# A change to a kernel

A Trainium2 kernel in Tile. Each change is traced through the code before it is run; then its result is given, and at the end why.

## The inputs

From the reference program:

~~~python
D_MODEL = 1024
BATCH = 1
SEQ = 256
DEPTH = 1
CHUNK = 64
D_MIX = D_MODEL
N_GROUPS = 4
GROUP_W = D_MIX // N_GROUPS
HEAD_DIM = 64
FOX_HEADS = GROUP_W // HEAD_DIM
FOX_DH = HEAD_DIM
Q_BLOCK = 128
FOX_BIAS_INIT = 2.0
GDN_HEADS = GROUP_W // HEAD_DIM
GDN_DK = HEAD_DIM
GDN_DV = HEAD_DIM
GDN_CONV = 4
HG_HEADS = GROUP_W // HEAD_DIM
HG_DK = HEAD_DIM
HG_DV = HEAD_DIM
HG_KW = HG_HEADS * HG_DK
GLA_HEADS = GROUP_W // HEAD_DIM
GLA_DV = HEAD_DIM
GLA_DK = HEAD_DIM // 2
GLA_KW = GLA_HEADS * GLA_DK
GLA_RANK = 16
GLA_NORM = 16.0
LA_BLOCK = 16
D_FF = ((8 * D_MODEL // 3 + 255) // 256) * 256
FFN_CONV = 3
EPS = 1e-6
IN_SIZES = (
    3 * GROUP_W, FOX_HEADS,
    3 * GROUP_W, GDN_HEADS, GDN_HEADS, GROUP_W,
    HG_KW, HG_KW, GROUP_W, GROUP_W,
    2 * GLA_KW, GROUP_W, GLA_RANK, GROUP_W,
)
IN_COLS = sum(IN_SIZES)
DEPTH_2 = 2
N_A_LAYERS = DEPTH_2 // 2
N_B_LAYERS = DEPTH_2 - N_A_LAYERS
CONV_WIDTH = 3
N_HEADS = 8
HEAD_DIM_2 = D_MODEL // (2 * N_HEADS)
def setup_inputs(seed=0):
    out = dict(first_inputs(seed))
    for name, value in second_inputs(seed + 1).items():
        if name != "x":
            out[name + "_2"] = value
    return out
def setup_inputs(seed=0):
    import zlib
    import numpy as np
    out = dict(_drawn_inputs(seed))
    spreads = {}
    factors = {'fox_b_f': 67.952, 'gla_b_gk': 3.324, 'ffn_conv_b': 2.87, 'g_pre_ple_2': 4.64}
    for name, (base, spread) in spreads.items():
        noise = np.random.default_rng([zlib.crc32(name.encode()), seed]).standard_normal(out[name].shape)
        drawn = base * np.exp(spread * noise) if base else spread * noise
        out[name] = jnp.asarray(drawn.astype(out[name].dtype))
    for name, factor in factors.items():
        out[name] = (out[name] * factor).astype(out[name].dtype)
    return out
~~~

## The kernel

This version passes the check below. Parts that the changes do not touch are left out, as marked.

~~~python
import math
from contextlib import ExitStack
import numpy as np
import concourse.bass as bass
import concourse.tile as tile
from concourse import mybir
F32 = mybir.dt.float32
F32R = mybir.dt.float32r
I32 = mybir.dt.int32
AF = mybir.ActivationFunctionType
ALU = mybir.AluOpType
PSUM = bass.MemoryType.PSUM
P = 128
T = 256
# ... lines 15 to 20 left out
UW = 1024
# ... lines 22 to 24 left out
def in_col_tiles():
    o = {}
    off = 0
    for name, n in (("fq", 256), ("fk", 256), ("fv", 256), ("ff", 4), ("dq", 256), ("dk", 256),
                    ("dv", 256), ("db", 4), ("da", 4), ("dz", 256), ("hq", 256), ("hf", 256),
                    ("hi", 256), ("hg", 256), ("lq", 128), ("lk", 128), ("lv", 256), ("lgk", 16),
# ... lines 31 to 41 left out
PAR, NPAR = _layout([
# ... lines 43 to 46 left out
    ("fqn", 1), ("fkn", 1), ("fon", 1), ("don", 1), ("hon", 1), ("lon", 1),
# ... lines 48 to 51 left out
CON, NCON = _layout([
    ("ident", 128), ("bones", 128), ("fmask", 256), ("umask", 128),
# ... lines 54 to 57 left out
def build_consts():
# ... lines 59 to 66 left out
    put("ident", np.eye(P))
# ... lines 68 to 75 left out
    for n in (128, 32, 8):
        put(f"rs{n}", np.broadcast_to((t % n != 0)[None, :], (P, T)))
# ... lines 78 to 110 left out
class Stream:
# ... lines 112 to 122 left out
    def emit_unit(self):
        nc, u = self.nc, self.emitted
        while len(self.raws) <= u:
# ... lines 126 to 128 left out
        hi = self.hip.tile([P, UW], F32R, name=f"whi{u}", tag="whi")
        lo = self.lop.tile([P, UW], F32R, name=f"wlo{u}", tag="wlo")
        for a in range(0, valid, UW // 2):
            b = min(valid, a + UW // 2)
            nc.scalar.copy(hi[:, a:b], r[:, a:b])
        nc.vector.tensor_tensor(out=lo[:, :valid], in0=r[:, :valid], in1=hi[:, :valid].bitcast(F32),
                                op=ALU.subtract)
        self.units[u] = (hi, lo)
        self.emitted += 1
    def block(self, name, k, m, n=1):
        pos = len(self.order)
        u, o = divmod(pos * P, UW)
        while self.emitted < min(self.nu, u + self.ahead + 1):
# ... lines 142 to 145 left out
        hi, lo = self.units[u]
        return hi[:, o:o + P * n], lo[:, o:o + P * n]
class Net:
    def __init__(self, ctx, tc, xin, wst, par, con, con2, pin, lam, out, dbg=None):
# ... lines 150 to 162 left out
        self.con_t = cp.tile([P, NCON], F32, name="con")
# ... lines 164 to 175 left out
        nc.gpsimd.dma_start(self.con_t, con)
# ... lines 177 to 187 left out
    def con(self, name, i=0, n=None):
        o, w = CON[name]
        n = w if n is None else n
        return self.con_t[:, o + i:o + i + n]
# ... lines 192 to 197 left out
    def act(self, out, in_, func, **k):
        b = k.get("bias", 0.0)
        if isinstance(b, (int, float)) and b != 0.0:
            k["bias"] = self.bias(b)[:in_.shape[0]] if in_.shape[0] != P else self.bias(b)
        return self.nc.scalar.activation(out=out, in_=in_, func=func, **k)
    def tt(self, out, a, b, op):
        return self.nc.vector.tensor_tensor(out=out, in0=a, in1=b, op=op)
# ... lines 205 to 210 left out
    def mm(self, out, lhsT, rhs, start=True, stop=True):
        return self.nc.tensor.matmul(out, lhsT, rhs, start=start, stop=stop)
    def bank(self, tag, shape=(P, 2, T)):
        self.bank_i += 1
        return self.pp.tile(list(shape), F32, name=f"{tag}{self.bank_i}", tag=tag)
# ... lines 216 to 220 left out
    def mark(self, name):
        self.last = name
        if self.dbg is not None and "marks" in self.dbg:
            self.dbg["marks"].append((self.nc.next_id(), name))
# ... lines 225 to 229 left out
        if self.dbg is not None and name in self.dbg:
# ... lines 231 to 236 left out
    def gemm(self, name, banks, groups, xh, xl, kouter, K=KD, k0=0, klast=None):
        self.mark('gemm '+name)
        klast = K - 1 if klast is None else klast
        if kouter:
            for k in range(K):
                for ps, g in zip(banks, groups):
                    for j, m in enumerate(g):
                        self.mm3(ps[:, j], self.st.block(name, k, m), xh[:, k], xl[:, k],
                                 k == 0 and j == 0, k == K - 1 and j == len(g) - 1)
        else:
            for ps, g in zip(banks, groups):
                for j, m in enumerate(g):
                    for k in range(K):
                        self.mm3(ps[:, j], self.st.block(name, k, m), xh[:, k], xl[:, k], k == 0, k == K - 1)
    def gemm_tok(self, name, ps, m, xh, xl):
        self.mark('gemm_tok '+name)
        for k in range(KD):
            self.gemm_tok_k(name, ps, m, xh, xl, k)
    def gemm_tok_k(self, name, ps, m, xh, xl, k):
        wh, wl = self.st.block(name, k, m, 2)
        for b in range(2):
            c = slice(b * P, b * P + P)
            o = ps[:, b]
# ... lines 260 to 262 left out
    def split(self, hi, lo, src):
        self.nc.scalar.copy(hi, src)
        self.tt(lo, src, hi.bitcast(F32), ALU.subtract)
    def split_gain(self, gname, xh=None, xl=None):
        self.mark('split_gain ')
        xh = self.xh if xh is None else xh
        xl = self.xl if xl is None else xl
        for k in range(KD):
            self.split_gain_k(gname, k, xh, xl)
    def split_gain_k(self, gname, k, xh, xl):
        g = self.par(gname, k)
        self.act(xh[:, k], self.x[:, k], AF.Identity, scale=g)
        self.stt(xl[:, k], self.x[:, k], g, xh[:, k].bitcast(F32), ALU.mult, ALU.subtract)
    def rstd(self, rp, name, tp=None, tag="sq", tag0=None):
        self.mark('rstd ')
        nc = self.nc
        tp = rp if tp is None else tp
        kw = {} if tp is not rp else {"bufs": 2}
        acc = tp.tile([P, 2, T], F32, name=f"sacc_{name}", tag="sacc" if tp is rp else tag, **({} if tp is not rp else {"bufs": 1}))
        for j in range(4):
            if j == 0:
                self.act(acc, self.x[:, 0:2], AF.Square)
            else:
                sq = tp.tile([P, 2, T], F32, name=f"sq_{name}{j}", tag=tag, **kw)
                self.act(sq, self.x[:, 2 * j:2 * j + 2], AF.Square)
                self.tt(acc, acc, sq, ALU.add)
        a1 = tp.tile([P, T], F32, name=f"sa_{name}", tag=tag, **kw)
        self.tt(a1, acc[:, 0], acc[:, 1], ALU.add)
        ss = self.ring() if tag0 is None else self.bank(tag0)
        self.mm(ss[:, 0], self.ones, a1)
        return self.rsqrt(rp, ss[:, 0], [P, T], 1.0 / D, name)
    def rsqrt(self, rp, src, shape, scale, name, tag="rs", bufs=1, mul=None):
        r = rp.tile(shape, F32, name=f"r_{name}", tag=tag, bufs=bufs)
        self.act(r, src, AF.Ln, scale=scale, bias=EPS)
        self.act(r, r, AF.Exp, scale=-0.5)
        return r
    def two(self, r, n=2):
        return r.rearrange("p (a t) -> p a t", a=1).to_broadcast([P, n, T])
    def silu_inplace(self, tp, x, shape, name, tag):
        e = tp.tile(shape, F32, name=f"e_{name}", tag=tag)
        self.act(e, x, AF.Exp, scale=-1.0)
        self.ts(e, e, 1.0e18, ALU.min, 1.0, ALU.add)
        self.act(e, e, AF.Ln)
        self.act(e, e, AF.Exp, scale=-1.0)
        self.tt(x, x, e, ALU.mult)
    def mixers(self):
        tc = self.tc
        with ExitStack() as es:
            pool = lambda name, bufs: es.enter_context(tc.tile_pool(name=name, bufs=bufs))
            self.mx = pool("mx", 1)
            self.gp = pool("gp", 2)
            self.hp = pool("hp", 3)
            self.mh, self.ml = self.xh, self.xl
            self.in_proj()
            acc = self.bankacc()
            self.gemm_korder("w_out", acc, self.mh, self.ml, (0, 1, 4, 5, 6, 7, 2, 3))
            return acc
    def gemm_korder(self, name, acc, xh, xl, ks):
        self.mark("korder " + name)
        for i, k in enumerate(ks):
            for m in range(8):
                self.mm3(acc[m // 2][:, m % 2], self.st.block(name, k, m), xh[:, k], xl[:, k],
                         i == 0 and m % 2 == 0, i == len(ks) - 1 and m % 2 == 1)
# ... lines 326 to 332 stand in the diff
        for k in range(KD):
            self.split_gain_k("norm1", k, xh, xl)
# ... lines 335 to 345 stand in the diff
        nc.vector.tensor_copy(rcol, rc[:, 0:2])
        mq = mx.tile([P, 2, T], F32, name="mq")
        self.tt(mq[:, 0], bs[0][:, 0], rs, ALU.mult)
        self.stt(mq[:, 1], bs[0][:, 1], 32.0 ** -0.5, rs, ALU.mult, ALU.mult)
        self.misc(mq[:, 0])
        uu = [self.gdn_u(bs[i], nm) for i, nm in ((1, "k"), (2, "q"), (3, "v"))]
        threads = {"g": self.gdn(*uu)}
        res = {}
        def fm_step(nm, cols=(0, 1), scale=None, dst=None):
            b = self.bank("A")
            self.gemm(nm, [b], [cols], xh, xl, False)
            self.mark("evac " + nm)
            d = mx.tile([P, len(cols), T], F32, name=f"s_{nm}") if dst is None else dst
            self.tt(d, b[:, 0:len(cols)], self.two(rs, len(cols)), ALU.mult)
            res[nm] = d
        def tok_step(nm):
            b = self.bank("A")
            self.gemm_tok(nm, b, 0, xh, xl)
            v = self.x[:, 6:8] if nm == "fv" else mx.tile([P, 2, T], F32, name=f"v_{nm}")
            for j in range(2):
                self.act(v[:, j], b[:, j], AF.Copy, scale=rcol[:, j:j + 1])
# ... lines 367 to 388 stand in the diff
            self.zg[kt] = res[nm]
        for nm, kt in (("hg", 4), ("lg", 6), ("dz", 2)):
            steps.append(lambda nm=nm, kt=kt: gate(nm, kt))
        lab = {}
        rate = {"g": 6, "h": 6, "f": 5}
        def advance():
            for key in list(threads):
                for _ in range(rate[key]):
                    try:
                        if key in lab:
                            self.mark(lab[key])
                        next(threads[key])
                        lab[key] = self.last
                    except StopIteration:
                        del threads[key]
                        break
        for st in steps:
            st()
            advance()
        while threads:
            advance()
        for kt in (4, 6, 2):
            self.finish(kt)
        nc.sync.dma_start(self.x, self.xin)
    def finish(self, kt, gated=True):
        self.mark(f"finish{kt}")
        o = self.on[kt]
        if gated:
            self.tt(o, o, self.zg[kt], ALU.mult)
        self.split(self.mh[:, kt:kt + 2], self.ml[:, kt:kt + 2], o)
    def headnorm(self, bank, gname, kt, tp):
        self.mark("headnorm " + gname)
        gp = self.gp
        sq = gp.tile([P, 2, T], F32, name=f"hn{kt}", tag="t" + tp)
        self.act(sq, bank, AF.Square)
        yield
        ms = self.bank(tp)
        self.mm(ms, self.con("bones"), sq)
# ... lines 427 to 433 stand in the diff
        self.on[kt] = o
        yield
    def misc(self, m):
        self.mark("misc ")
        mx, gp = self.mx, self.gp
        w = gp.tile([P, T], F32, name="mw", tag="t1", bufs=2)
        self.ts(w, m, self.par("mbias"), ALU.add, self.con("sgn"), ALU.mult)
        a = gp.tile([P, T], F32, name="ma", tag="t1", bufs=2)
        self.act(a, w, AF.Abs)
        self.act(a, a, AF.Exp, scale=-1.0)
        self.act(a, a, AF.Ln, bias=1.0)
        self.stt(a, w, 0.0, a, ALU.max, ALU.add)
        sc = mx.tile([P, 1], F32, name="msc")
        self.act(sc, self.par("alog"), AF.Exp)
        self.ts(sc, sc, -1.0, ALU.mult)
        self.ts(a, a, sc, ALU.mult)
# ... lines 450 to 457 stand in the diff
        self.tt(u[:, :, 3:], bank, self.rsb, ALU.mult)
        return u
    def gdn_conv(self, u, t0, nm):
        self.mark("gdn_conv " + nm)
        v = self.gp.tile([P, 2, T], F32, name=f"dc{nm}", tag=f"dc{nm}", bufs=1)
        w = lambda h, j: self.par("dconv", 4 * (t0 + h) + j)
        for h in range(2):
            self.act(v[:, h], u[:, h, 3:], AF.Copy, scale=w(h, 3))
        for j in (2, 1, 0):
            for h in range(2):
                self.stt(v[:, h], u[:, h, j:j + T], w(h, j), v[:, h], ALU.mult, ALU.add)
        yield
        self.silu_inplace(self.gp, v, [P, 2, T], f"dc{nm}", "tg")
        yield
        return v
    def l2(self, x, name):
        gp = self.gp
        sq = gp.tile([P, 2, T], F32, name=f"l2{name}", tag="tg")
        self.act(sq, x, AF.Square)
        ms = self.bank("g")
        self.mm(ms, self.con("bones"), sq)
        yield
        r = self.rsqrt(gp, ms, [P, 2, T], 1.0, f"l2{name}", tag="tg", bufs=2)
        yield
        return r
    def gdn(self, uk, uq, uv):
        nc, mx, gp = self.nc, self.mx, self.gp
        k = yield from self.gdn_conv(uk, 2, "k")
        self.mark("gdn a")
# ... lines 487 to 493 stand in the diff
        kq = mx.tile([P, 2, 2, T], F32, name="kq", tag="X4", bufs=2)
        rk = yield from self.l2(k, "k")
        self.tt(k, k, rk, ALU.mult)
        bb = self.bank("g")
        for t in range(2):
# ... lines 499 to 506 stand in the diff
        Dm = mx.tile([P, 4, 2, P], F32, name="Dm", tag="X4", bufs=2)
        eg = gp.tile([P, 4, P], F32, name="eg", tag="dcq", bufs=1)
        wc = mx.tile([P, 4], F32, name="wc")
        for hp in range(2):
            gb = self.bank("g")
            for j in range(2):
                self.mm(gb[:, j], self.con("sel", (2 * hp + j) * P, P)[0:4], self.C[0:4])
            for j in range(2):
                h = 2 * hp + j
                for b in range(2):
                    self.stt(Dm[:, h, b], gb[:, j, b * P:b * P + P], ng[:, b, h:h + 1], self.con("umask"),
                             ALU.add, ALU.min)
            self.act(Dm[:, 2 * hp:2 * hp + 2], Dm[:, 2 * hp:2 * hp + 2], AF.Exp)
            self.act(eg[:, 2 * hp:2 * hp + 2], gb[:, :, P:], AF.Exp)
            self.tt(wc[:, 2 * hp:2 * hp + 2], gb[:, :, P - 1], ng[:, 0, 2 * hp:2 * hp + 2], ALU.add)
            yield
        self.act(wc, wc, AF.Exp)
# ... lines 524 to 547 left out
        Nc = mx.tile([P, 2, 4, 32], F32, name="Nc")
        for b in range(2):
            for g in range(4):
                s = slice(32 * g, 32 * g + 32)
                nc.any.tensor_copy(Nc[s, b], UK[s, :, 2 * P * b + 32 * g:2 * P * b + 32 * g + 32])
        yield
        self.mark("gdn inv")
        V = {}
        def bmat(b, l):
            B = gp.tile([P, 4, 32], F32, name=f"Bm{b}{l}", tag=f"Bm{b}", bufs=2)
            msk = self.con("gm", 32 * l, 32).rearrange("p (a r) -> p a r", a=1).to_broadcast([P, 4, 32])
            self.tt(B, Nc[:, b], msk, ALU.mult)
            return B
        idm = self.con("i32").rearrange("p (a r) -> p a r", a=1).to_broadcast([P, 4, 32])
# ... lines 562 to 568 stand in the diff
                Bl[b] = bmat(b, l)
                L[b] = gp.tile([P, 4, 32], F32, name=f"L{b}{l}", tag=f"L{b}", bufs=1)
                nc.vector.transpose(out=L[b].rearrange("p a r -> p (a r)"), in_=V[b].rearrange("p a r -> p (a r)"))
            yield
            for b in range(2):
                pw = self.bank("g", (P, 4, 32))
                for h in range(4):
                    for g in range(4):
                        s = slice(32 * g, 32 * g + 32)
                        self.mm(pw[s, h], Bl[b][s, h], L[b][s, h])
                W[b] = gp.tile([P, 4, 32], F32, name=f"W{b}{l}", tag=f"W{b}", bufs=1)
                nc.scalar.copy(W[b], pw)
            yield
            for b in range(2):
                pv = self.bank("g", (P, 4, 32))
                for h in range(4):
                    for g in range(4):
                        s = slice(32 * g, 32 * g + 32)
                        self.mm(pv[s, h], W[b][s, h], V[b][s, h])
                vn = gp.tile([P, 4, 32], F32, name=f"V{b}{l}", tag=f"V{b}", bufs=2)
                self.tt(vn, V[b], pv, ALU.subtract)
                V[b] = vn
# ... lines 591 to 605 stand in the diff
        for b in range(2):
            if b == 1:
                px = self.bank("g", (P, 4, 64))
                for h in range(4):
                    self.mm(px[:, h], UK[:, h, P:2 * P], X[:, 0, h])
                self.tt(R[:, 1], R[:, 1], px, ALU.subtract)
                yield
            for i in range(4):
                s = slice(32 * i, 32 * i + 32)
                if i > 0:
                    pr = self.bank("g", (P, 4, 64))
                    for h in range(4):
                        self.mm(pr[s, h], UK[0:32 * i, h, 2 * P * b + 32 * i:2 * P * b + 32 * i + 32], X[0:32 * i, b, h])
                    self.tt(R[s, b], R[s, b], pr[s], ALU.subtract)
                px = self.bank("g", (P, 4, 64))
                for h in range(4):
                    self.mm(px[s, h], V[b][s, h], R[s, b, h])
                nc.scalar.copy(X[s, b], px[s])
                yield
                if b == 0:
                    qk_part(i)
                    yield
        ob = self.bank("g")
        for h in range(4):
            o = ob[64 * (h % 2):64 * (h % 2) + 64, h // 2]
            self.mm(o, X[:, 0, h], UQ[:, h, 0:2 * P], True, False)
            self.mm(o[:, P:], X[:, 1, h], UQ[:, h, 2 * P:], False, True)
# ... lines 633 to 644 stand in the diff
        head = (lambda e, j: 2 * j + e) if wide else (lambda e, j: 2 * e + j)
        hsl = (lambda e: slice(e, None, 2)) if wide else (lambda e: slice(2 * e, 2 * e + 2))
        AT = mx.tile([P, 4, 3 * P], F32, name=f"AT{pre}", tag="AT", bufs=4)
        nc.gpsimd.memset(AT, 0.0)
        acc = mx.tile([P, 2, 4, 32], F32, name=f"acc{pre}", tag="lacc", bufs=2)
        lows, mids = [], []
# ... lines 651 to 657 stand in the diff
            for e in range(2):
                pp = slice(64 * e, 64 * e + 64)
                for j in range(2):
# ... lines 661 to 667 stand in the diff
                    for b in range(2):
                        for g in range(4):
                            c = slice(b * P + 32 * g, b * P + 32 * g + 32)
                            self.mm(lows[e][32 * g:32 * g + 32, lv % 3, j, b], lhs[pp, j if wide else 0, c],
                                    rhs[pp, j, c])
        def low_take(l0):
            for j in range(l0, l0 + 3):
                msk = self.con("hm", 32 * j, 32)
                for e in range(2):
                    src = lows[e][:, j % 3].rearrange("p t b r -> p (t b) r")
                    if j == 0:
                        self.tt(acc[:, e], src, bc(msk, 4), ALU.mult)
                    else:
                        nc.vector.copy_predicated(acc[:, e], bc(msk.bitcast(I32), 4), src)
        for i, h in enumerate((128, 64, 32, 16, 8, 4, 2, 1)):
            if h in (128, 32, 8):
# ... lines 684 to 690 stand in the diff
                self.act(wf[:, :, 0], wf[:, :, 0], AF.Exp)
                self.act(wf[:, :, 1], gf[:, :, 1], AF.Exp)
            else:
                gff = g.rearrange("p t (n c) -> p (t n) c", c=2 * h)
                self.tt(W.rearrange("p t (n c) -> p (t n) c", c=2 * h), gff,
                        gff[:, :, h - 1:h].to_broadcast([P, nb, 2 * h]), ALU.subtract)
                self.act(wf[:, :, 0], wf[:, :, 0], AF.Exp, scale=-1.0)
                self.act(wf[:, :, 1], wf[:, :, 1], AF.Exp)
            yield
            if wide:
# ... lines 701 to 718 stand in the diff
            elif h == 32:
                for b in range(2):
                    for g2 in (0, 2):
                        c = b * P + 32 * g2
                        pairs(lambda e, j, l, r: self.mm(mids[e][32 * g2:32 * g2 + 32, j, b, 64:96], l, r), W, Wr,
                              slice(c, c + 32), slice(c + 32, c + 64))
                at4 = AT.rearrange("p h (b c) -> p h b c", c=P)
                for e in range(2):
                    nc.scalar.copy(at4[0:64, hsl(e), 0::2, 64:P], mids[e][0:64, :, :, 0:64])
                    for g2 in (0, 2):
                        s = slice(32 * g2, 32 * g2 + 32)
                        nc.any.tensor_copy(at4[s, hsl(e), 0::2, 32 * g2 + 32:32 * g2 + 64], mids[e][s, :, :, 64:96])
            else:
                lv = {16: 0, 8: 1, 4: 2, 2: 3, 1: 4}[h]
                low_mm(lv, W, Wr)
                if lv == 2:
                    yield
                    low_take(0)
            yield
        low_mm(5, k, q)
        yield
        low_take(3)
        yield
        order = "p (t e) r -> p e t r" if wide else "p (e t) r -> p e t r"
        for g in range(4):
            s = slice(32 * g, 32 * g + 32)
            for b in range(2):
                nc.any.tensor_copy(
# ... lines 747 to 759 stand in the diff
        lbp = self.par("hlb", 0, 2)
        lb = mx.tile([P, 2], F32, name="lb")
        sm = mx.tile([P, 2], F32, name="lbs")
        om = mx.tile([P, 2], F32, name="lbo")
        lo = mx.tile([P, 2], F32, name="lbl")
        self.tt(lb, lbp, lbp, ALU.subtract)
        self.act(lb, lb, AF.Exp)
        nc.vector.reciprocal(sm, lb)
        self.tt(sm, sm, lb, ALU.mult)
        self.tt(lb, sm, sm, ALU.subtract)
        self.ts(om, lb, -1.0, ALU.mult, 1.0, ALU.add)
        self.act(lo, om, AF.Ln)
        sh = [P, 2, T]
        e = gp.tile(sh, F32, name="hfe", tag="th")
        self.act(e, u, AF.Abs)
        self.act(e, e, AF.Exp, scale=-1.0)
        self.act(e, e, AF.Ln, bias=1.0)
        yield
        ls = mx.tile(sh, F32, name="hls")
        self.stt(ls, u, 0.0, e, ALU.min, ALU.subtract)
        self.tt(u, ls, u, ALU.subtract)
        yield
        for t in range(2):
            self.act(u[:, t], u[:, t], AF.Exp, bias=lo[:, t:t + 1])
        r = gp.tile(sh, F32, name="hfr", tag="th")
        self.ts(r, ls, -43.0, ALU.max)
        self.act(r, r, AF.Exp, scale=-1.0)
        for t in range(2):
            self.act(r[:, t], r[:, t], AF.Ln, scale=lb[:, t:t + 1], bias=om[:, t:t + 1])
        yield
        self.tt(ls, ls, r, ALU.add)
        q0 = gp.tile(sh, F32, name="hq0", tag="th")
        self.act(q0, q, AF.Exp, scale=-1.0)
        self.ts(q0, q0, 1.0e18, ALU.min, 1.0, ALU.add)
        self.act(q0, q0, AF.Ln)
# ... lines 795 to 805 stand in the diff
        yield
        e = gp.tile([P, T], F32, name="le", tag="t1", bufs=2)
        self.act(e, u, AF.Abs)
        self.act(e, e, AF.Exp, scale=-1.0)
        self.act(e, e, AF.Ln, bias=1.0)
        a = mx.tile([P, 1, T], F32, name="lla")
        self.stt(a[:, 0], u, 0.0, e, ALU.min, ALU.subtract)
        self.ts(a[:, 0], a[:, 0], 1.0 / 16.0, ALU.mult)
        yield
# ... lines 815 to 823 stand in the diff
        gq = mx.tile([P, 1], F32, name="fgq")
        self.ts(gq, self.par("fqn"), 0.125, ALU.mult)
        for x, g, nm in ((q, gq, "q"), (k, self.par("fkn"), "k")):
            sq = gp.tile([P, 2, T], F32, name=f"fx{nm}", tag="tf")
            self.act(sq, x, AF.Square)
            ms = self.bank("f")
            self.mm(ms, self.con("bones"), sq)
            yield
            r = self.rsqrt(gp, ms, [P, 2, T], 1.0 / 64, f"fx{nm}", tag="tf", bufs=2)
            self.stt(x, x, g, r, ALU.mult, ALU.mult)
            yield
        mxs = mx.tile([P, 4, 2], F32, name="fmx")
        sm = mx.tile([P, 4, 2], F32, name="fsm")
        PT = mx.tile([P, 4, 3 * P], F32, name="fPT", tag="AT", bufs=4)
        Pms = {}
        def soft(h):
            t, p0 = h // 2, 64 * (h % 2)
            pp = slice(p0, p0 + 64)
            ps = self.bank("f", (P, 3 * P))
            sel = self.con("sel", h * P, P)[64:128] if h % 2 else self.con("self", t * P, P)[0:64]
            cr = self.C[64:128] if h % 2 else self.C[0:64]
            self.mm(ps[:, P:], q[pp, t, P:], k[pp, t], True, False)
            self.mm(ps[:, P:], sel, cr, False, True)
            self.mm(ps[:, 0:P], q[pp, t, 0:P], k[pp, t, 0:P], True, False)
            self.mm(ps[:, 0:P], sel, cr[:, 0:P], False, True)
            yield
            Pm = Pms[h] = gp.tile([P, 3 * P], F32, name=f"fP{h}", tag="fP", bufs=2)
            for i, (c, msk) in enumerate(((slice(0, P), self.con("fmask", P, P)), (slice(P, 3 * P), self.con("fmask")))):
                dst = Pm[:, c]
                nc.vector.tensor_tensor_reduce(out=dst, in0=ps[:, c], in1=msk, scale=-1.0, scalar=3.0e38, op0=ALU.add,
                                               op1=ALU.min, accum_out=mxs[:, h, i:i + 1])
                self.act(dst, dst, AF.Exp, scale=-1.0, bias=mxs[:, h, i:i + 1], accum_out=sm[:, h, i:i + 1])
# ... lines 856 to 860 left out
        def turn(h):
            pt = self.bank("f", (P, 3, P))
            for j in range(3):
                nc.tensor.transpose(pt[:, j], Pms[h][:, j * P:j * P + P], self.con("ident"))
            nc.any.tensor_copy(PT[:, h], pt.rearrange("p a b -> p (a b)"))
        for h in range(4):
            yield from soft(h)
            turn(h)
            yield
        ob = self.bank("f")
        for h in range(4):
            o = ob[64 * (h % 2):64 * (h % 2) + 64, h // 2]
# ... lines 873 to 875 left out
        yield from self.headnorm(ob, "fon", 0, "f")
    def add_plain(self, acc, gname):
        self.mark('add_plain ')
        for j in range(4):
            self.tt(self.x[:, 2 * j:2 * j + 2], self.x[:, 2 * j:2 * j + 2], acc[j], ALU.add)
            for k in (2 * j, 2 * j + 1):
                self.split_gain_k(gname, k, self.xh, self.xl)
    def add_normed(self, rp, parts, gpost, gpres, name, filler=None, final=False):
        self.mark("add_normed " + name)
# ... lines 885 to 894 left out
        self.mark("add_normed2 " + name)
# ... lines 896 to 909 left out
    def ffn(self, name, cname, taps, bias, mid=None):
        self.mark('ffn '+name)
        nc, tc = self.nc, self.tc
        acc = None
        with ExitStack() as es:
            wk = es.enter_context(tc.tile_pool(name=f"wk_{name}", bufs=2))
# ... lines 916 to 920 left out
            def up_mm(i):
                self.mark(f"{name}_up{i}")
                ps = self.ring()
                for h in range(2):
                    for k in range(KD):
                        self.mm3(ps[:, h], self.st.block(name + "_up", k, h * NFF + i), self.xh[:, k],
                                 self.xl[:, k], k == 0, k == KD - 1)
                return ps
            def up_post(i, ps):
                self.mark(f"{name}_post{i}")
                u = U[i % 3]
                self.tt(u[:, :, 2:], ps, st["rsb"], ALU.mult)
# ... lines 933 to 951 left out
            def down(i):
                self.mark(f"{name}_down{i}")
# ... lines 954 to 957 left out
            st["rsb"] = self.two(self.rstd(wk, name))
            self.mark("ffn " + name)
            banks = [self.ring() for _ in range(NK)]
# ... lines 961 to 979 left out
    def shortconv(self):
        self.mark('shortconv ')
        nc, tc = self.nc, self.tc
        with ExitStack() as es:
            wk = es.enter_context(tc.tile_pool(name="wk_sc", bufs=2))
# ... lines 985 to 990 left out
            r = self.rstd(wk, "sc")
# ... lines 992 to 994 left out
            self.mark("shortconv")
            banks = [self.ring() for _ in range(3)]
            def post(j, b):
                gc, uu, gb = b
                p = wk.tile([P, 2, T], F32, name=f"scp{j}", tag="scp")
                self.tt(p, gc, st["r2"], ALU.mult)
# ... lines 1001 to 1009 left out
                self.tt(v, v, gb, ALU.mult)
# ... lines 1011 to 1027 left out
            for j in range(1, 4):
                b = []
                for c in (1, 2, 0):
                    ps = self.ring()
                    self.gemm("w_sc_in", [ps], [(8 * c + 2 * j, 8 * c + 2 * j + 1)], self.xh, self.xl, False)
                    b.append(ps)
# ... lines 1034 to 1037 left out
    def ple_proj(self, i, half):
        ph, pl = self.ph[i]
        banks = [self.ring() for _ in range(2)]
        g = [(4 * half, 4 * half + 1), (4 * half + 2, 4 * half + 3)]
        self.gemm(f"ple_proj{i}", banks, g, ph, pl, False, K=2)
        for b, (m, _) in zip(banks, g):
            self.nc.scalar.copy(self.pr[i][:, m:m + 2], b)
# ... lines 1045 to 1053 left out
    def ple(self, i, wk):
        pr = self.pr[i]
        y = []
        rs = self.rstd(wk, f"ple{i}")
        banks = [self.ring() for _ in range(2)]
        self.gemm(f"ple_gate{i}", banks, [(0, 1), (2, 3)], self.xh, self.xl, True)
        def post(k, n, ps):
            g = wk.tile([P, n, T], F32, name=f"pg{i}{k}", bufs=1)
            self.tt(g, ps[:, 0:n], self.two(rs, n), ALU.mult)
# ... lines 1063 to 1069 left out
        for m in ((4, 5), (6,), (7,)):
            ps = self.ring()
            self.gemm(f"ple_gate{i}", [ps], [m], self.xh, self.xl, False)
            post(m[0], len(m), ps)
        return y
    def bias_setup(self, bp, part):
# ... lines 1076 to 1078 left out
        self.mark("bias_anti")
# ... lines 1080 to 1084 left out
    def bias_tables(self, bp, tp):
        self.mark('bias_tables ')
        nc = self.nc
        ps = self.ring((P, 512))
# ... lines 1089 to 1091 left out
        self.mm(ps[0:8, 0:384], self.par("relb", 0, 8)[0:32], con2("onehot")[0:32])
        t = tp.tile([P, 384], F32, name="btab")
        self.tt(t[0:8], ps[0:8, 0:384], con2("brow")[0:8], ALU.add)
# ... lines 1095 to 1102 left out
        nc.scalar.dma_start(lam, self.lam_in.rearrange("(a b) c -> a b c", a=1).to_broadcast([P, 4, 64]))
# ... lines 1104 to 1107 left out
        self.act(s, s, AF.Exp)
# ... lines 1109 to 1113 left out
    def diff_attn(self, kvh, kvl):
        nc, tc = self.nc, self.tc
        with ExitStack() as es:
            wk = es.enter_context(tc.tile_pool(name="wk_da", bufs=2))
            vt = wk.tile([P, 2, 8, P], F32, name="vt", bufs=1)
# ... lines 1119 to 1122 left out
            def evac_qk(hp, pk, pq):
                for nm, ps, r in (("k", pk, "r"), ("q", pq, "r8")):
                    t = wk.tile([P, 2, T], F32, name=f"{nm}t{hp}", tag=nm + "t")
                    self.tt(t, ps, self.two(st[r]), ALU.mult)
                    for j in range(2):
                        qk[nm, 2 * hp + j] = t[:, j]
            def v_evac(c, ps):
                for b in range(2):
                    self.act(vt[:, b, 2 * c:2 * c + 2].rearrange("p a b -> p (a b)"), ps[:, b], AF.Copy,
                             scale=st["rcol"][:, b:b + 1])
                st["v"].add(c)
            def attn(h):
                q, k = qk["q", h], qk["k", h]
                self.mark(f"attn{h}")
                tag = "gh"[h % 2]
                sb = [self.bank(tag, (P, 3 * P)) for _ in range(2)]
# ... lines 1139 to 1147 left out
                for qb, cc, bias in cs:
                    for m in range(2):
# ... lines 1150 to 1152 left out
                        self.act(dst, dst, AF.Exp, scale=-1.0, bias=mx[:, qb, m:m + 1],
# ... lines 1154 to 1158 left out
                for qb, c, _ in cs:
# ... lines 1160 to 1163 left out
                for j in range(3):
                    nc.tensor.transpose(pt[:, j], at[:, j * P:j * P + P], self.con("ident"))
                aT = wk.tile([P, 3, P], F32, name=f"daT{h}", tag="daT")
                nc.scalar.copy(aT, pt)
                yield
                while h // 2 not in st["v"]:
                    yield
                po = self.bank("f", (P, 2, T))
                self.mm(po[:, 0], vt[:, 0, h], aT[:, 0:2].rearrange("p a b -> p (a b)"), True, False)
                self.mm(po[:, 0, P:], vt[:, 1, h], aT[:, 2], False, True)
# ... lines 1174 to 1184 left out
            r = self.rstd(wk, "da")
# ... lines 1186 to 1188 left out
            rc = self.ring((P, 512))
            for b in range(2):
                self.mm(rc[:, b:b + 1], r[:, b * P:b * P + P], self.con("ident", 0, 1))
            rcol = wk.tile([P, 2], F32, name="rcol2", bufs=1)
            nc.vector.tensor_copy(rcol, rc[:, 0:2])
            st["rcol"] = rcol
            self.mark("da_kouter")
# ... lines 1196 to 1205 left out
            threads = [attn(h) for h in range(2)]
            lab = {}
            def advance(n):
                for t in list(threads):
                    for _ in range(n):
                        try:
                            if id(t) in lab:
                                self.mark(lab[id(t)])
                            next(t)
                            lab[id(t)] = self.last
                        except StopIteration:
                            threads.remove(t)
                            break
            def v_step(c):
                self.mark(f"da_v{c}")
                ps = self.bank("A")
                self.gemm_tok("w_kv", ps, 8 + 2 * c, kvh, kvl)
                v_evac(c, ps)
            for hp in range(1, 4):
                self.mark(f"da_qk{hp}")
                pk, pq = self.bank("A"), self.bank("A")
                self.gemm("w_kv", [pk], [(2 * hp, 2 * hp + 1)], kvh, kvl, False)
                advance(3)
                self.mark(f"da_qk{hp}")
                self.gemm("w_q", [pq], [(2 * hp, 2 * hp + 1)], self.xh, self.xl, False)
                evac_qk(hp, pk, pq)
                advance(3)
                threads.append(attn(2 * hp))
                threads.append(attn(2 * hp + 1))
                v_step(hp)
                advance(3)
            while threads:
                advance(1)
            self.acc_tags, self.ring_tags = "AAgg", "hf"
# ... lines 1240 to 1242 left out
    def run(self):
# ... lines 1244 to 1270 left out
        for i in range(2):
            with ExitStack() as es:
                wk = es.enter_context(tc.tile_pool(name=f"wk_ple{i}", bufs=1))
# ... lines 1274 to 1292 left out
def pack_params(I):
# ... lines 1294 to 1305 left out
    for n, s in (("fqn", "fox_qn_g"), ("fkn", "fox_kn_g"), ("fon", "fox_on_g"), ("don", "gdn_on_g"),
                 ("hon", "hg_on_g"), ("lon", "gla_on_g")):
# ... lines 1308 to 1351 left out
    per = CW // P
# ... lines 1353 to 1355 left out
def build(nc, dbg_names=(), marks=None):
    def dram(name, shape, kind="ExternalInput"):
        return nc.dram_tensor(name, list(shape), F32, kind=kind).ap()
    args = [dram("xin", (P, KD, T)), dram("wst", (NCHUNK, P, CW)), dram("par", (P, NPAR)),
            dram("con", (P, NCON)), dram("con2", (P, NCON2)), dram("pin", (2, P, 2, T)), dram("lam", (4, 64)),
# ... lines 1361 to 1369 left out
def host_arrays(I, order):
    con, con2 = build_consts()
    return {"xin": fm(I["x"][0]), "wst": pack_weights(I, order), "par": pack_params(I), "con": con, "con2": con2,
            "pin": np.stack([fm(I["p_2"][i, 0]) for i in range(2)]),
            "lam": np.ascontiguousarray(I["diff_lambda_2"][0])}
def kernel(**inputs):
    import concourse.bacc as bacc
    from concourse.bass_utils import run_bass_kernel_spmd
    I = {k: np.asarray(v) for k, v in inputs.items()}
# ... lines 1379 to 1383 left out
~~~

## The check

Each version is built for the chip and then run in the instruction-level simulator with its race detector on. The run must end, and the outputs must be finite and agree with the reference within bounds. A version can fail by a data race, a semaphore race, a deadlock, NaN or inf, wrong values, a read of memory that it has not written, or a refusal by the build. The simulator fills memory that was never written with NaN and refuses most reads of bytes that still belong to an earlier tile. Tile gives a tile its slot at its first write; tiles of one tag take their slots in the order in which the code first writes them, while other ready work may be reordered; a deadlock over slots is found when the kernel is built.

## Change 1, to the kernel above

~~~diff
--- before.py
+++ after.py
@@ -326,7 +326,7 @@
     def in_proj(self):
         nc = self.nc
         xh, xl, mx, gp = self.xh, self.xl, self.mx, self.gp
-        bs = [self.bank(t) for t in "ffAA"]
+        bs = [self.bank(t) for t in "AAgh"]
         names = [("misc", 0), ("lq", 0), ("dk", 0), ("dk", 1), ("dq", 0), ("dq", 1), ("dv", 0), ("dv", 1)]
         self.mark("proj0")
         self.st.ahead = 0
@@ -335,11 +335,13 @@
             for j, (nm, m) in enumerate(names):
                 self.mm3(bs[j // 2][:, j % 2], self.st.block(nm, k, m), xh[:, k], xl[:, k],
                          k == 0 and j % 2 == 0, k == KD - 1 and j % 2 == 1)
+            if k == 5:
+                rs = self.rstd(mx, "n1", gp, "tg", "f")
+                self.mark("proj0")
         self.st.ahead = 3
-        rs = self.rstd(mx, "n1", gp, "tg", "g")
         rsb = self.two(rs)
         self.rs, self.rsb = rs, rsb
-        rc = self.bank("h", (P, 512))
+        rc = self.bank("f", (P, 512))
         for b in range(2):
             self.mm(rc[:, b:b + 1], rs[:, b * P:b * P + P], self.con("ident", 0, 1))
         rcol = mx.tile([P, 2], F32, name="rcol")
@@ -367,22 +369,22 @@
             res[nm] = v
         def start(which):
             if which == "h":
-                def hg():
-                    yield from self.hgrn(res["hf"], res["hq"], res["hi"])
+                threads["h"] = self.hgrn(res["hf"], res["hq"], res["hi"])
+            else:
+                def lf():
                     yield from self.gla(mq, res)
-                threads["h"] = hg()
-            else:
-                def fox():
+                    while "fv" not in res:
+                        yield
                     yield from self.fox(res["fq"], res["fk"], res["fv"])
                     self.finish(0, False)
                     yield
-                threads["f"] = fox()
-        fqk = mx.tile([P, 2, 2, T], F32, name="fqk", tag="X4", bufs=2)
+                threads["f"] = lf()
+        fqk = mx.tile([P, 2, 2, T], F32, name="fqk")
         self.zg = {}
-        steps = [lambda: fm_step("hf"), lambda: fm_step("hq"), lambda: tok_step("hi"), lambda: start("h"),
+        steps = [lambda: fm_step("lk", (0,)), lambda: tok_step("lv"), lambda: start("f"),
+                 lambda: fm_step("hf"), lambda: fm_step("hq"), lambda: tok_step("hi"), lambda: start("h"),
                  lambda: fm_step("fq", dst=fqk[:, 0]), lambda: fm_step("fk", dst=fqk[:, 1]),
-                 lambda: tok_step("fv"), lambda: start("f"),
-                 lambda: fm_step("lk", (0,)), lambda: tok_step("lv")]
+                 lambda: tok_step("fv")]
         def gate(nm, kt):
             fm_step(nm, dst=self.x[:, kt - 2:kt])
             self.silu_inplace(self.gp, res[nm], [P, 2, T], f"z{nm}", "tf")
@@ -427,7 +429,7 @@
         yield
         r = self.rsqrt(gp, ms, [P, 2, T], 1.0 / 64, f"hn{kt}", tag="t" + tp, bufs=2)
         yield
-        o = self.mx.tile([P, 2, T], F32, name=f"on{kt}", tag="on", bufs=4)
+        o = self.mx.tile([P, 2, T], F32, name=f"on{kt}", tag="on", bufs=3)
         self.stt(o, bank, self.par(gname), r, ALU.mult, ALU.mult)
         if not hasattr(self, "on"):
             self.on = {}
@@ -450,8 +452,8 @@
         self.C = mx.tile([P, T], F32, name="mC")
         self.nc.vector.tensor_tensor_scan(out=self.C, data0=self.con("rstm"), data1=a, initial=0.0,
                                           op0=ALU.mult, op1=ALU.add)
-        self.beta = mx.tile([P, T], F32, name="mbeta")
-        self.act(self.beta[32:36], a[32:36], AF.Exp)
+        self.act(self.C[32:36], a[32:36], AF.Exp)
+        self.beta = self.C
     def gdn_u(self, bank, nm):
         u = self.gp.tile([P, 2, T + 3], F32, name=f"du{nm}", tag="du", bufs=3)
         self.nc.gpsimd.memset(u[:, :, 0:3], 0.0)
@@ -487,7 +489,10 @@
         gc = self.bank("g", (P, 512))
         for b in range(2):
             self.mm(gc[:, 4 * b:4 * b + 4], self.C[0:4, b * P:b * P + P], self.con("ident", 0, 4)[0:4])
+            self.mm(gc[:, 8 + 4 * b:12 + 4 * b], self.beta[32:36, b * P:b * P + P], self.con("ident", 32, 4)[32:36])
         ng = mx.tile([P, 2, 4], F32, name="ng")
+        bcol = mx.tile([P, 8], F32, name="bcol")
+        nc.vector.tensor_copy(bcol, gc[:, 8:16])
         self.ts(ng, gc[:, 0:8].rearrange("p (b h) -> p b h", b=2), -1.0, ALU.mult)
         q = yield from self.gdn_conv(uq, 0, "q")
         self.mark("gdn b")
@@ -499,8 +504,6 @@
             self.mm(bb[:, t], self.con("selb", t * P, P)[32:36], self.beta[32:36])
         self.tt(kq[:, :, 0], k, bb, ALU.mult)
         yield
-        bs = gp.tile([P, 2, T], F32, name="bs", tag="tg")
-        nc.scalar.copy(bs, bb)
         rq = yield from self.l2(q, "q")
         self.stt(kq[:, :, 1], q, 0.125, rq, ALU.mult, ALU.mult)
         self.mark("gdn c")
@@ -562,7 +565,6 @@
         for b in range(2):
             V[b] = gp.tile([P, 4, 32], F32, name=f"V{b}0", tag=f"V{b}", bufs=2)
             self.tt(V[b], idm, bmat(b, 0), ALU.subtract)
-        R = mx.tile([P, 2, 4, 64], F32, name="dR")
         for l in range(1, 5):
             L, Bl, W = {}, {}, {}
             for b in range(2):
@@ -591,15 +593,15 @@
             yield
             if l == 1:
                 v = yield from self.gdn_conv(uv, 4, "v")
-                self.tt(v, v, bs, ALU.mult)
-                yield
             elif l == 2:
+                R = gp.tile([P, 2, 4, 64], F32, name="dR", tag="du", bufs=3)
                 vt = self.bank("g", (P, 2, 4, 64))
                 for b in range(2):
                     for t in range(2):
                         nc.tensor.transpose(vt[:, b, 2 * t:2 * t + 2].rearrange("p h e -> p (h e)"),
                                             v[:, t, b * P:b * P + P], self.con("ident"))
-                nc.scalar.copy(R, vt)
+                self.tt(R.rearrange("p b h e -> p (b h) e"), vt.rearrange("p b h e -> p (b h) e"),
+                        bcol.rearrange("p (a c) -> p a c", c=1).to_broadcast([P, 8, 64]), ALU.mult)
                 yield
         self.mark("gdn solve")
         X = gp.tile([P, 2, 4, 64], F32, name="dX", tag="dcv", bufs=1)
@@ -633,12 +635,12 @@
         yield
         yield from self.headnorm(ob, "don", 2, "g")
     def scan(self, a, n2, pre, n):
-        g = self.hp.tile([P, n2, T], F32, name=f"G{pre}{n}", tag="G", bufs=2)
+        g = self.hp.tile([P, n2, T], F32, name=f"G{pre}{n}", tag="G" + pre, bufs=2)
         for t in range(n2):
             self.nc.vector.tensor_tensor_scan(out=g[:, t], data0=self.con(f"rs{n}"), data1=a[:, t],
                                               initial=0.0, op0=ALU.mult, op1=ALU.add)
         return g
-    def linattn(self, q, k, a, v, n2, pre, gname, kt):
+    def linattn(self, q, k, a, v, n2, pre, gname, kt, tg):
         self.mark("linattn " + pre)
         nc, mx, hp = self.nc, self.mx, self.hp
         wide = n2 == 2
@@ -651,7 +653,7 @@
         bc = lambda m, n: m.rearrange("p (a r) -> p a r", a=1).to_broadcast([P, n, 32])
         flat = lambda x, h: x.rearrange("p t (n c h) -> p (t n) c h", c=2, h=h)
         if not wide:
-            wj = [mx.tile([P, 2, T], F32, name=f"wj{i}") for i in range(2)]
+            wj = [mx.tile([P, 2, T], F32, name="wj")]
             for w in wj:
                 nc.gpsimd.memset(w, 0.0)
         def pairs(out, lhs, rhs, lsl, rsl):
@@ -661,7 +663,7 @@
                     out(e, j, lhs[pp, j if wide else 0, lsl], rhs[pp, j, rsl])
         def low_mm(lv, lhs, rhs):
             if lv % 3 == 0:
-                lows[:] = [self.bank("h", (P, 3, 2, 2, 32)) for _ in range(2)]
+                lows[:] = [self.bank(tg, (P, 3, 2, 2, 32)) for _ in range(2)]
             for e in range(2):
                 pp = slice(64 * e, 64 * e + 64)
                 for j in range(2):
@@ -684,7 +686,7 @@
                 g = self.scan(a, n2, pre, h)
             gf = flat(g, h)
             nb = gf.shape[1]
-            W = hp.tile([P, n2, T], F32, name=f"W{pre}{h}", tag="he", bufs=3)
+            W = hp.tile([P, n2, T], F32, name=f"W{pre}{h}", tag="he" + pre, bufs=3)
             wf = flat(W, h)
             if h in (128, 32, 8):
                 self.tt(wf[:, :, 0], gf[:, :, 0, h - 1:h].to_broadcast([P, nb, h]), gf[:, :, 0], ALU.subtract)
@@ -701,18 +703,18 @@
                 self.tt(wf[:, :, 1], wf[:, :, 1], flat(q, h)[:, :, 1], ALU.mult)
                 Wr = W
             else:
-                Wr = wj[i % 2]
+                Wr = wj[0]
                 for j in range(2):
                     self.tt(flat(Wr[:, j:j + 1], h)[:, :, 1], wf[:, :, 1], flat(q[:, j:j + 1], h)[:, :, 1], ALU.mult)
             self.tt(wf[:, :, 0], wf[:, :, 0], flat(k, h)[:, :, 0], ALU.mult)
             yield
             if h == 128:
-                ps = [self.bank("h", (P, 2, P)) for _ in range(2)]
+                ps = [self.bank(tg, (P, 2, P)) for _ in range(2)]
                 pairs(lambda e, j, l, r: self.mm(ps[e][:, j], l, r), W, Wr, slice(0, P), slice(P, T))
                 for e in range(2):
                     nc.scalar.copy(AT[:, hsl(e), P:2 * P], ps[e])
             elif h == 64:
-                mids = [self.bank("h", (P, 2, 2, 96)) for _ in range(2)]
+                mids = [self.bank(tg, (P, 2, 2, 96)) for _ in range(2)]
                 for b in range(2):
                     pairs(lambda e, j, l, r: self.mm(mids[e][0:64, j, b, 0:64], l, r), W, Wr,
                           slice(b * P, b * P + 64), slice(b * P + 64, b * P + P))
@@ -747,13 +749,13 @@
                     AT[s, :, 2 * P * b + 32 * g:2 * P * b + 32 * g + 32].rearrange(order, e=2),
                     acc[s].rearrange("p e (t b) r -> p e t b r", b=2)[:, :, :, b])
         yield
-        ob = self.bank("h")
+        ob = self.bank(tg)
         for h in range(4):
             o = ob[64 * (h % 2):64 * (h % 2) + 64, h // 2]
             self.mm(o, v[:, 0, 64 * h:64 * h + 64], AT[:, h, 0:2 * P], True, False)
             self.mm(o[:, P:], v[:, 1, 64 * h:64 * h + 64], AT[:, h, 2 * P:], False, True)
         yield
-        yield from self.headnorm(ob, gname, kt, "h")
+        yield from self.headnorm(ob, gname, kt, tg)
     def hgrn(self, u, q, v):
         self.mark("hgrn ")
         nc, mx, hp, gp = self.nc, self.mx, self.hp, self.gp
@@ -795,11 +797,11 @@
         self.act(q0, q0, AF.Exp, scale=-1.0)
         yield
         self.stt(q, q, 0.125, q0, ALU.mult, ALU.mult)
-        yield from self.linattn(q, u, ls, v, 2, "h", "hon", 4)
+        yield from self.linattn(q, u, ls, v, 2, "h", "hon", 4, "h")
     def gla(self, mq, res):
         self.mark("gla ")
         mx, gp = self.mx, self.gp
-        pg = self.bank("h", (P, T))
+        pg = self.bank("f", (P, T))
         self.mm(pg, self.par("wgk", 0, P)[96:112], mq[96:112, 0])
         u = gp.tile([P, T], F32, name="lu", tag="t1", bufs=2)
         self.act(u, pg, AF.Identity, bias=self.par("bgk"))
@@ -815,9 +817,7 @@
         qq = mx.tile([P, 2, T], F32, name="lqq")
         for j in range(2):
             self.act(qq[:, j], mq[:, 1], AF.Copy, scale=self.con("hsel", j, 1))
-        while "lv" not in res:
-            yield
-        yield from self.linattn(qq, res["lk"], a, res["lv"], 1, "l", "lon", 6)
+        yield from self.linattn(qq, res["lk"], a, res["lv"], 1, "l", "lon", 6, "f")
     def fox(self, q, k, v):
         self.mark("fox ")
         nc, mx, gp = self.nc, self.mx, self.gp
~~~

### Trace

1. Hunks in diff order.
- H1: `bs` PSUM tags "ffAA" become "AAgh".
- H2: `rstd` moves into the k loop at k == 5, bank tag "f"; `rc` moves from "h" to "f".
- H3: thread "h" runs `hgrn` alone; thread "f" runs `gla`, `fox`, `finish(0, False)`. `fqk` leaves tag "X4". Steps and weight blocks are reordered.
- H4: tag "on" goes from 4 slots to 3.
- H5: `beta` is written into `C[32:36]`.
- H6: extra matmul into `gc[:, 8:16]`; new tile `bcol`.
- H7: `bs` (copy of `bb`, tag "tg") removed.
- H8, H9: `R` moves to tag "du" and becomes `vt * bcol`.
- H10, H14: tags "G" and "he" split per mixer.
- H11 to H13, H15 to H20: `linattn` takes bank tag `tg`; one `wj` tile; `pg` on "f"; the "lv" loop removed.

2. PSUM slots. `self.bank(t) for t in "ffAA"` held two live tiles on "f" and two on "A". `low_mm` holds two on "h". Four tags in 8 banks give 2 slots each; the pool line is left out. New layout: `bs` takes A, A, g, h. `ss` and `rc` take the two "f" slots. Neither waits on a `bs` tile, since `rstd` and the `rc` matmuls read none of them. `bs[0..3]` are read by `mq` and `gdn_u` before any `fm_step` or thread asks for A, g or h. No cycle there.

3. Do two threads share a tag across a yield? "f" is used by `gla` then `fox`, in sequence inside `lf()`. "h" belongs to `hgrn` alone. In `gla`, `ps` (2 tiles) are evacuated before `mids`, `mids` before the first `lows`, and `low_take(0)` precedes `low_mm(3)`. `ob` and `ms` fill two slots in `headnorm`. "tf" is shared with the gates, but the gate's `e` is written and read inside one `silu_inplace`. `sq` is read by `self.mm(ms, ...)` before the yield in `fox`'s norm loop and after it in `headnorm`, and `r` is read by the thread's next instruction. At most one gate tile falls between, and it frees itself. "Gh", "Gl", "heh", "hel" remove the sharing that concurrent `linattn` calls would have caused. "lacc" has 2 slots for 2 tiles; `AT` has 4 slots.

4. Tag "on": four tiles (`on6`, `on0`, `on4`, `on2`), three slots. `on4`, `on6`, `on2` are released only by `for kt in (4, 6, 2): self.finish(kt)`, after all threads end. `on0` is released by `finish(0, False)` inside `lf()`. So if `on0` is written fourth, its `stt` needs a slot freed by a later `finish`. Are those blocked by `on0`? Count first.

Thread "f", rate 5, starts at step 3. `gla` has 2 printed yields before `linattn`. `linattn` has 8 × 3 + 1 (lv == 2) + 3 + 1 + 1 = 30, then 2 in `headnorm` before `o`. So `on6` is written on call 35 and `gla` uses 35 yields; 35/5 = 7 advances, steps 3 to 9. `fox` begins at step 10, where `tok_step("fv")` has just run. `fox`: 4 yields in the norm loop, 4 × (1 + 1) printed plus those in lines 856 to 860 and 873 to 875 (left out), 2 in `headnorm`. With 14 printed, `on0` falls at call 15, advance 12; with about five unseen, advance 13.

Thread "h", rate 6, starts at step 7: 4 + 30 + 2 = 36 yields, `on4` on call 37, advance 13. Within an advance the order is g, f, h.

Thread "g", rate 6 from step 1: 2 + 2 + 2 + 1 + 2 + 2 = 11, then 1, 12 for the levels, 2 + 1, solve 8 + 1 + 4 = 13, then 1 + 2, total 43 printed; lines 524 to 547 are left out. `on2` lands near advance 8 or 9. Order: `on2`/`on6`, `on0`, `on4`. `on4` is fourth and takes the slot `on0` frees at `finish(0, False)`, two calls later in thread "f".

5. Does that release depend on `on4`? `finish(0)` splits `on0` into `mh[:, 0:2]` and `ml[:, 0:2]`, which alias `xh` and `xl`, so besides the write of `on0` it follows the earlier readers of `xh` and `xl`, not `on4`. Gates are steps 11 to 13 and read `xh`. If `finish(0)` is traced at advance 12, the `dz` gate gemm at step 13 would read overwritten `xh[:, 0:2]`. That needs a count. `on0` on call 15 is the last call of advance 12; its trailing yield ends that call. `finish(0, False)` runs on call 16, in advance 13, after step 13's gate. Unprinted yields only delay it. One check on the start: 35 yields end exactly at advance 9, so `fox` starts on the first call of advance 10, and calls 1–5, 6–10, 11–15 fall in advances 10, 11, 12. The margin is one call, and it holds. `res["fv"]` sits in `self.x[:, 6:8]`; gates write `x[:, 2:4]`, `x[:, 4:6]`, `x[:, 0:2]`, disjoint from it.

If unseen yields push `on0` past `on4` (six or more), `on0` waits for one of `finish(4)`, `finish(6)` and `finish(2)`, whose inputs (the `on` tiles, `zg` and the `xh` readers) do not depend on `on0`. Reordering of ready work then resolves it.

6. H5. `act` overwrites `C[32:36]` after the scan. Readers: `C[0:4]`, `C[64:128]`, and `C[0:64]` against `con("self")`. Rows 32 to 35 previously held scan values and now hold exp of `a`, which is nonpositive (softplus times `sc`, negated exp), so finite in (0, 1]. The selector contents are left out; rows of gdn beta carry no forget gate. The scan writes all 128 rows first, so nothing unwritten is read.

7. H6. Four single-shot matmuls share one bank. The Trainium skill, PSUM — Partial Sum Buffer, states that a first matmul clears bits, not data, so columns 0 to 15 survive. Both operands start at partition 32, and `ident[32:36, 32:36]` is the identity. Output column 8 + 4b + h holds beta of head h at token bP + p. Both readers are on VectorE. The gdn thread first advances after `misc`, so `self.beta` exists.

8. H9. `vt[:, b, 2t:2t+2]` gives head index 2t + e, flattened `(b h)` = 4b + h, matching `bcol`. One PSUM input, legal. `R` is the fourth "du" tile in 3 slots; `uk` and `uq` are long consumed. `X` on "dcv" follows the transposes that read `v`. Removing `bs` drops a held "tg" slot.

9. `wj`. With one tile, first halves hold stale values from earlier levels rather than some zeros. With two tiles the same staleness existed from level 2 on. At h = 128, 64, 32 only second halves are sliced; low levels pass through masks: `copy_predicated`, and a multiply at j == 0 on finite data, since the memset covers the tile. Tile orders the write-after-read. `lk`, `lv` precede `start("f")`, replacing the removed loop.

10. Space. Added per partition: "Gl" 2 KiB, "hel" 3 KiB, `fqk` 4 KiB. Removed: "on" 2, `mbeta` 1, `dR` 2, `wj` 2. Net about +2 KiB; the total cannot be formed from the printed lines. "X4" now holds `kq` and `Dm` only, as printed.

11. Weighing. No fault follows on every schedule. The riskiest access is `finish(0, False)` overwriting `xh[:, 0:2]`, closed by the `yield` after `self.on[kt] = o`, which places it after the last gate. SBUF space and the three "on" slots remain lesser risks. A pass is expected.

Verdict before the run: it passes the check (chance of passing: 66 in 100).

### Result

The version failed with a data race.

~~~text
PsumBankConflict: PSUM bank conflict (core 0): PE WRITE(g8_489) and the earlier PE WRITE(g8_489) both use PSUM bank 3, partitions 0-31, and nothing orders them: the earlier instruction is PE instruction #227 and engine PE is only synchronized with PE instructions through #218. PSUM collision: two Tensor Engine matmuls from different row tiles (stationary operands at SBUF partitions 0 and 32, tiling mode 32x128) write the same PSUM bank quadrant (partitions 0-127 and 0-127) without ordering. The PE array runs different row tiles of one tiling mode concurrently; on trn2 this is NRT error 1004 (PSUM_COLLISION) at 4 or more fp32 columns per matmul and silently wrong sums at 1-2 columns.
Prior Instruction I-490 :  PE Matmult wait:S[DVE_49]>=45 out=[dt.float32@g8_489_set:[[512, 128], [1, 4]]] in=[dt.float32@con_74_set:[[3075, 4], [1, 4]], dt.float32@mC_406_set:[[256, 4], [1, 128]]] start_tensor_calc=True stop_tensor_calc=True tile_size=(32, 128) tile_position=(0, 0) 
Current Instruction I-491 :  PE Matmult wait:S[Activation_49]>=54 out=[dt.float32@g8_489_set+8:[[512, 128], [1, 4]]] in=[dt.float32@con_74_set+98432:[[3075, 4], [1, 4]], dt.float32@mC_406_set+8192:[[256, 4], [1, 128]]] start_tensor_calc=True stop_tensor_calc=True tile_size=(32, 128) tile_position=(32, 0) 
~~~

## Trying a fix

The message names two TensorE writes to `g8_489`, PSUM bank 3. I-490 writes columns 0 to 3 from `mC_406` rows 0 to 3, tile position (0, 0); I-491 writes columns 8 to 11 from rows 32 to 35, position (32, 0). They are the b = 0 pair of `self.mm(gc[:, 4 * b:4 * b + 4], ...)` and the added `self.mm(gc[:, 8 + 4 * b:12 + 4 * b], self.beta[32:36, ...], ...)`. That added line is the fault. Disjoint columns give no protection, and queue order does not separate different row tiles of one tiling mode in one bank quadrant. A repair needs a separate bank for the beta transposes, which keeps `bcol` and the shared C tile. Other printed banks keep row tiles apart: `bb` uses rows 32 to 35 only, `lows` and `mids` split by `e`, and the inverse's tiles write different quadrants.

~~~diff
--- before.py
+++ after.py
@@ -488,10 +488,11 @@
         self.mark("gdn a")
         gc = self.bank("g", (P, 512))
+        gbt = self.bank("g", (P, 512))
         for b in range(2):
             self.mm(gc[:, 4 * b:4 * b + 4], self.C[0:4, b * P:b * P + P], self.con("ident", 0, 4)[0:4])
-            self.mm(gc[:, 8 + 4 * b:12 + 4 * b], self.beta[32:36, b * P:b * P + P], self.con("ident", 32, 4)[32:36])
+            self.mm(gbt[:, 4 * b:4 * b + 4], self.beta[32:36, b * P:b * P + P], self.con("ident", 32, 4)[32:36])
         ng = mx.tile([P, 2, 4], F32, name="ng")
         bcol = mx.tile([P, 8], F32, name="bcol")
-        nc.vector.tensor_copy(bcol, gc[:, 8:16])
+        nc.vector.tensor_copy(bcol, gbt[:, 0:8])
         self.ts(ng, gc[:, 0:8].rearrange("p (b h) -> p b h", b=2), -1.0, ALU.mult)
         q = yield from self.gdn_conv(uq, 0, "q")
~~~

`gc` now receives only row tile 0 and `gbt` only row tile 32, in two live tiles and so two banks. Tag "g" likely has two slots: `gc` and `gbt` fill them once `gdn_u` has read `bs[2]`, and `ng` and `bcol` free them before `bb`. No SBUF is added, and the failing version already passed the build. What remains is a value error or race later in the run that the first fault hid, such as the shared row range in `C`. Chance of passing: 85 in 100.

The patched version passed the check.

The run confirms that separate banks for the C and beta transposes remove the collision and that no second fault followed in the simulator; the patched version was not run on a chip. The patch cures the fault and keeps the whole change, at the price of one more "g" bank held until it is copied into `bcol`. That "g" has two slots rests on the left-out pool line. The try's "A repair needs a separate bank" is too strict: a wait between the two writes would satisfy the rule, and one matmul over `C[0:36]` against the matching identity columns would give both transposes from one row tile in one bank (neither was run).

## Why change 1 failed

The rule that decides is in the message and in the Trainium skill, PSUM — Partial Sum Buffer: different row tiles may not write one bank × quadrant at once, and software must synchronize them. The row tile follows from the operands' start partition. Before the change only the `C[0:4]` matmuls wrote `gc`, all from one row tile, so queue order sufficed. By that page a chip would be harmed too (not run on a chip).

The trace in hindsight. Step 7 visited the line and closed it on the wrong rule: "a first matmul clears bits, not data, so columns 0 to 15 survive." That settles the written-bits question only. The step noted "Both operands start at partition 32" and never set it beside the neighbouring matmul, whose slices `self.C[0:4, ...]` and `[0:4]` start at partition 0. It never asked whether queue order is enough between matmuls. The PSUM page it cited warns against two row tiles writing one bank.

Step 1 counts to H20 where the diff has 17 hunks. Step 4 miscounts yields: `headnorm` has three before `o`, not two, and `linattn` has 29 before `headnorm`, not 30. The two errors cancel for `on6` (call 35) and `on4` (call 37), but not elsewhere: thread "g" has 44 printed yields before `o`, and `on0` falls on call 16, in advance 13, or with five unseen yields on call 21, in advance 14, after `on4`. So step 5's margin is two calls, not one, its "six or more" is five or more, and the `yield` that step 11 credits is not what places `finish(0, False)` after the last gate. The conclusion that it comes after that gate stands. Step 4 also puts `finish(0, False)` two calls after `on0`; it runs on the next call, since one `yield` lies between them. Step 11's lesser risks, SBUF space and three "on" slots, stand unchanged in the patched version, which passed.

To carry over. When a change adds a small-K matmul into a PSUM tile that another matmul already writes, compare the start partitions of their operands. Different row tiles of one tiling mode writing the same bank and quadrant collide even at disjoint columns, unless a wait or an explicit drain orders them or each has its own PSUM tile.
